# A change to a kernel

A Trainium2 kernel in Tile. Each change is traced through the code before it is run; then its result is given, and at the end why.

## The inputs

From the reference program:

~~~python
D_MODEL = 1024
BATCH = 1
SEQ = 512
DEPTH = 1
CHUNK = 64
Q_BLOCK = 128
DA_HEADS = 4
DA_HEAD_DIM = 64
DA_WIDTH = DA_HEADS * 2 * DA_HEAD_DIM
SB_HEADS = 8
SB_HEAD_DIM = 64
SB_WIDTH = SB_HEADS * SB_HEAD_DIM
MIX_WIDTH = DA_WIDTH + SB_WIDTH
IN_WIDTH = 3 * DA_WIDTH + 3 * SB_WIDTH
REL_BUCKETS = 32
REL_MAX_DIST = 128
N_GROUPS = 4
EXPERTS_PER_GROUP = 8
N_EXPERTS = N_GROUPS * EXPERTS_PER_GROUP
TOP_K = 2
EXPERT_HIDDEN = 512
MOE_BLOCK = 256
EPS = 1e-6
CTX_LEN = 256
GRID_W = 64
FOURIER_GROUPS = 4
FOURIER_GROUP_DIM = 128
FOURIER_WIDTH = FOURIER_GROUPS * FOURIER_GROUP_DIM
MLA_HEADS = 8
QK_NOPE_DIM = 64
QK_ROPE_DIM = 32
V_HEAD_DIM = 64
Q_LORA_RANK = 256
KV_LORA_RANK = 128
MIX_WIDTH_2 = FOURIER_WIDTH + MLA_HEADS * V_HEAD_DIM
KV_COL = FOURIER_WIDTH + Q_LORA_RANK
IN_WIDTH_2 = FOURIER_WIDTH + Q_LORA_RANK + KV_LORA_RANK + QK_ROPE_DIM
D_FF = -(-8 * D_MODEL // (3 * 256)) * 256
ROPE_BASE = 10000.0
NORM_EPS = 1e-6
_drawn_inputs = setup_inputs
def setup_inputs(seed=0):
    out = dict(first_inputs(seed))
    for name, value in second_inputs(seed + 1).items():
        if name != "x":
            out[name + "_2"] = value
    return out
def setup_inputs(seed=0):
    import zlib
    import numpy as np
    out = dict(_drawn_inputs(seed))
    spreads = {}
    factors = {'qn_g': 2.677,
     'kn_g': 3.153,
     'lam_q1': 62.068,
     'sb_out_g': 2.824,
     'b_router_g': 53.608,
     'b_router_e': 6.544,
     'ctx_2': 3.155,
     'g_q_a_2': 8.0,
     'g_kv_a_2': 2.978,
     'lam_k2': 2.77,
     'subln_g': 4.071,
     'g_ffn': 2.86,
     'b_ada_2': 3.83,
     'g_post_mix_2': 4.877,
     'g_pre_ffn_2': 3.261,
     'g_post_ffn_2': 4.54}
    for name, (base, spread) in spreads.items():
        noise = np.random.default_rng([zlib.crc32(name.encode()), seed]).standard_normal(out[name].shape)
        drawn = base * np.exp(spread * noise) if base else spread * noise
        out[name] = __import__('jax').numpy.asarray(drawn.astype(out[name].dtype))
    for name, factor in factors.items():
        out[name] = (out[name] * factor).astype(out[name].dtype)
    return out
~~~

## The kernel

This version passes the check below. Parts that the changes do not touch are left out, as marked.

~~~python
import collections
import contextlib
import itertools
import math
import numpy as np
import concourse.bass as bass
from concourse import mybir
F32 = mybir.dt.float32
F32R = mybir.dt.float32r
BF16 = mybir.dt.bfloat16
I32 = mybir.dt.int32
AF = mybir.ActivationFunctionType
ALU = mybir.AluOpType
AX = mybir.AxisListType
PSUM = bass.MemoryType.PSUM
DRAM = bass.MemoryType.DRAM
P = 128
S = 512
D = 1024
NT = S // P
KD = D // P
EPS = 1e-6
NEG = -1e30
def constants():
# ... lines 25 to 45 left out
    c["rows"] = np.concatenate([
# ... lines 47 to 63 left out
def packed(I):
    c = constants()
    f = lambda a: np.asarray(a).reshape(-1)
    rows = np.zeros((P, P), np.float32)
    r = 0
    for nm, k in ROWS:
        rows[r:r + k] = f(I[nm]).reshape(k, -1) if f(I[nm]).size == k * P else np.tile(f(I[nm]), 2)
        r += k
    sq = c.pop("sq")
    c["sq"] = np.concatenate([sq[:, :P], rows, sq[:, P:]], axis=1)
    c["small"] = np.concatenate(
        [f(I["g_ffn"]).reshape(P, KD), f(I["c_2"]).reshape(P, KD), f(I["c_ctx_2"]).reshape(P, KD), c.pop("tok1"),
         np.concatenate([I["w_router_g"][0].reshape(P, KD, 4), I["w_router_e"][0].reshape(P, KD, 32)],
                        axis=2).reshape(P, -1), c.pop("rows")], axis=1)
# ... lines 78 to 84 left out
NW = 3
# ... lines 86 to 89 left out
PLACES = np.array([next(_small if n == 4 else _large) for n in STEPS for _ in range(n)])
class K:
    def __init__(self, tc, I, out, upto=9):
        self.tc, self.nc, self.I, self.out = tc, tc.nc, I, out
# ... lines 94 to 100 left out
        ):
            self.cp, self.kp, self.sm, self.dp = cp, kp, sm, dp
            pool = lambda nm, bufs=1: tc.tile_pool(name=nm, bufs=bufs, reuse_waits="tile")
            with tc.tile_pool(name="xgp", bufs=2) as self.xp, contextlib.ExitStack() as banks:
# ... lines 105 to 110 stand in the diff
                with pool("wst2", NW2) as self.wp2:
                    with pool("wsp2", 1) as self.sp, pool("p2") as p2:
                        self.phase2(p2)
                    if upto >= 3:
                        with pool("wsp3", 2) as self.sp, pool("p3a") as p:
# ... lines 116 to 121 stand in the diff
                for t in range(NT):
                    self.nc.sync.dma_start(out[t * P:(t + 1) * P, :], self.x[:, t, :])
    @contextlib.contextmanager
    def banks(self):
# ... lines 126 to 130 left out
        ):
            yield
    def name(self, s):
        self.n += 1
        return f"{s}_{self.n}"
# ... lines 136 to 145 left out
    def half(self, i):
        return tuple(self.kp.tile([P, 4, S], F32R, tag=f"{b}{i}", name=self.name(f"{b}{i}")) for b in ("hi", "lo"))
# ... lines 148 to 152 left out
    def xg(self, dt=F32):
        return self.xp.tile([P, 4, 512], dt, tag="xg", name=self.name("xg"))
    def slot(self, dt=F32):
        return self.wp2.tile([P, 2048], dt, tag="w", name=self.name("w"))
    def expert(self, ws, tiles=None):
        out = []
        for i in range(2):
            out.append([])
            for src in ws:
                k, n = src.shape[1], src.shape[2]
                w = tiles.pop(0) if tiles else self.slot()
                w = w.rearrange("p (k n) -> p k n", n=n)
# ... lines 165 to 174 stand in the diff
        return v
    def split(self, src, gain=None, dst=None, eng=None):
        nc = self.nc
        m, n = src.shape
        if dst is None:
            dst = [self.sp.tile([P, 512], F32R, tag=f"w{b}", name=self.name(f"w{b}"))[:m, :n] for b in ("hi", "lo")]
        if gain is not None:
            self.split_to(*dst, src, gain)
            return dst
        hi, lo = dst
        nc.scalar.activation(hi, src, AF.Copy)
        (eng or nc.vector).tensor_tensor(lo, src, hi.bitcast(F32), ALU.subtract)
        return hi, lo
# ... lines 188 to 211 left out
        for _ in range(3):
# ... lines 213 to 219 left out
    def setup(self, win):
        nc, I, cp = self.nc, self.I, self.cp
        cst = cp.tile([P, 2 * P], F32, name="cst")
# ... lines 223 to 229 stand in the diff
        xd(0)
        wd(0)
        wd(1)
# ... lines 233 to 247 left out
    def setup_rest(self):
        nc, I, cp = self.nc, self.I, self.cp
        csq = self.tmp[:, 3584:3840]
# ... lines 251 to 255 left out
        self.identb, self.sbmask, self.tri, self.ones = (cb[:, i * P:(i + 1) * P] for i in range(4))
# ... lines 257 to 263 left out
    def norm_rows(self, src, sq):
        nc = self.nc
        nt = src.shape[1]
        ss = self.sm.tile([P, 16], F32, tag="ss", name=self.name("ss"))
        for t in range(nt):
            nc.scalar.activation(sq[:, :D], src[:, t, :], AF.Square, accum_out=ss[:, t:t + 1])
        return self.rsqrt(ss[:, :nt], 1.0 / D, nt)
    def split_to(self, hi, lo, src, gain):
        nc = self.nc
        nc.scalar.activation(hi, src, AF.Identity, scale=gain)
        nc.vector.scalar_tensor_tensor(lo, src, gain, hi.bitcast(F32), ALU.mult, ALU.subtract)
    def phase1(self, p1):
        nc, I, tc = self.nc, self.I, self.tc
        v, sc, te, gp = nc.vector, nc.scalar, nc.tensor, nc.gpsimd
        T = lambda shape, nm, dt=F32, bufs=1: p1.tile(shape, dt, tag=nm, bufs=bufs, name=self.name(nm))
        win = I["w_in"][0].rearrange("(k p) n -> p k n", p=P)
        w = self.setup(win)
# ... lines 281 to 287 stand in the diff
                ps = self.psum()
                for j in range(4):
                    te.transpose(ps[:, j * P:(j + 1) * P], self.xin[:, t, (4 * i + j) * P:(4 * i + j + 1) * P], self.ident)
                hi, lo = (b[:, :, t * P:(t + 1) * P] for b in halves[i])
                pv = ps.rearrange("p (j q) -> p j q", j=4)
                sc.activation(hi, pv, AF.Copy)
                v.tensor_tensor(lo, pv, hi.bitcast(F32), ALU.subtract)
# ... lines 295 to 314 left out
        for i, f in enumerate((0.125, -0.125)):
# ... lines 316 to 320 left out
        tmp = self.tmp
        oh = tmp[:32, :768]
# ... lines 323 to 327 left out
        bt = tmp[:, 768:1408]
# ... lines 329 to 332 left out
        both = self.kp.tile([P, 2, 4, S], F32, tag="x", name="dak_bias")
# ... lines 334 to 340 left out
        lv = tmp[:, 3204:3460].rearrange("p (i d) -> p i d", i=4)
        nc.sync.dma_start(tmp[:, 3204:3460], I["lams"].to_broadcast([P, 256]))
        ld = T([P, 4], "ld")
        lp = tmp[:, 3460:3524]
        for i in range(2):
            v.tensor_tensor(lp, lv[:, 2 * i, :], lv[:, 2 * i + 1, :], ALU.mult)
            v.tensor_reduce(ld[:, i:i + 1], lp, AX.X, ALU.add)
        sc.activation(ld[:, 2:4], ld[:, 0:2], AF.Exp)
        lam = T([P, 1], "lam")
# ... lines 350 to 365 stand in the diff
                sc.activation(rrow, ps, AF.Copy)
            for k in range(KD):
                wh, wl = self.split(w[:, k, :], gain(k))
                for j in range(4):
                    s = slice(j * P, (j + 1) * P)
                    self.mm3(ac[j], (wh[:, s], wl[:, s]), hx(k), k == 0, k == KD - 1)
# ... lines 372 to 389 stand in the diff
            for k in range(KD):
                wb = self.split(w[:, k, :], gain(k))
                for t in range(NT):
                    s = slice(t * P, (t + 1) * P)
                    self.mm3(ac[t], hx(k, s), wb, k == 0, k == KD - 1)
                    if k == KD - 1:
                        done(t, ac[t])
                yield
        def values(dst):
            return lambda t, a: v.tensor_scalar(dst[t], a, rx[:, t:t + 1], None, ALU.mult)
        def normed(dst, g):
            def done(t, a):
                raw = dst[:, t, :]
# ... lines 403 to 408 left out
                gp.tensor_tensor(sq, raw.rearrange("p (h d) -> p h d", d=64),
# ... lines 410 to 416 left out
                later.append(turn)
# ... lines 418 to 420 left out
        ada = self.ada(T)
        def finish(o, t, nh, put, scale=None):
            dh = 512 // nh
            oc = T([P, 512], "oc")
            if scale is None:
                sc.activation(oc, o, AF.Copy)
            else:
                for h in range(nh):
                    hs = slice(h * dh, h * dh + dh)
                    sc.activation(oc[:, hs], o[:, hs], AF.Copy, scale=scale[:, h:h + 1])
            sq = T([P, 512], "nsq", bufs=2)
            gp.tensor_tensor(sq, oc, oc, ALU.mult)
# ... lines 433 to 435 left out
            gp.tensor_tensor(sq.rearrange("p (h d) -> p h d", h=nh), oc.rearrange("p (h d) -> p h d", h=nh),
# ... lines 437 to 443 left out
        def weighted(o, w, n, vt, cols, bank, vec=False):
# ... lines 445 to 450 left out
            else:
                sc.activation(wt[:, :n], ps[:, :n], AF.Copy)
# ... lines 453 to 455 left out
        gp.memset(ones, 1.0)
        def attention(front, back, end, done, ahead):
            turns = [(t, j) for t in reversed(range(NT)) for j in range(4)]
            todo = collections.defaultdict(list)
            o = None
            u = 0
            while u < len(turns) or any(k >= u for k in todo):
                if u < len(turns):
                    t, j = turns[u]
                    todo[u + ahead].append((t, j, front(t, j)))
                for act in todo[u]:
# ... lines 467 to 473 left out
                    if j == 3:
                        todo[u + DL].append(end(t, o))
                        todo[u + DL].append(lambda t=t: done(t))
                u += 1
                yield
        def sb_front(t, j):
            n = (t + 1) * P
# ... lines 481 to 489 stand in the diff
            for a in range(2):
                g = T([P, S], "g", bufs=3)
                w = wbuf[(8 * t + 2 * j + a) % 8]
                for b, i in ((g, 1), (w, 0)):
# ... lines 494 to 496 left out
                (gp if a else v).tensor_tensor(w[:, :n - 1], w[:, :n - 1], g[:, 1:n], ALU.mult)
                ws.append(w)
            return ws
        def sb_back(t, j, o, ws):
            for a in range(2):
                h = 2 * j + a
                hs = slice(h * 64, h * 64 + 64)
                weighted(o[:, hs], ws[a], (t + 1) * P, sbv, hs, self.accum, a == 0)
        osb = {}
        def pair():
            return [self.sp.tile([P, 512], F32R, tag=f"w{b}", name=self.name(f"o{b}")) for b in ("hi", "lo")]
# ... lines 508 to 513 left out
        def da_front(t, h):
            n = (t + 1) * P
            z = [self.psum() for _ in range(2)]
            for a, r in enumerate(halves):
                te.matmul(z[a][:, :n], daq[r, t, h * P:(h + 1) * P], dak[r, :t + 1, h * P:(h + 1) * P],
                          start=True, stop=True)
# ... lines 520 to 526 stand in the diff
            v.tensor_scalar(st[:, 2:4], st[:, 0:2], -1.0, None, ALU.mult)
            for a in range(2):
                sc.activation(pr[a][:, :n], pr[a][:, :n], AF.Exp, bias=st[:, 2 + a:3 + a],
# ... lines 530 to 535 left out
            v.scalar_tensor_tensor(pr[1][:, :n], pr[1][:, :n], st[:, 7:8], pr[0][:, :n], ALU.mult, ALU.subtract)
# ... lines 537 to 541 left out
            put = lambda s, p: sc.activation(daq[:, t, :].rearrange("p (h q) -> p h q", h=4), p, AF.Identity,
                                             scale=self.cv("subln_g"))
            return finish(o, t, 4, put, nr[t])
# ... lines 545 to 555 stand in the diff
                raw = T([P, S], f"dav{b % 4}")
                nc.sync.dma_start(raw, wo[:, 4 * i + k, cs])
                hi, lo = (w[:, cs] for w in wos[i][k])
                sc.activation(hi, raw, AF.Copy)
                v.tensor_tensor(lo, raw, hi.bitcast(F32), ALU.subtract)
                if b % 2:
                    yield
# ... lines 563 to 565 left out
        def project(t):
            od = pair()
            sc.activation(od[0], daq[:, t, :], AF.Copy)
            v.tensor_tensor(od[1], daq[:, t, :], od[0].bitcast(F32), ALU.subtract)
            for n in range(2):
                cs = slice(n * 512, n * 512 + 512)
                ac = self.accum()
                for k in range(8):
                    ob = osb[t] if k < 4 else od
                    self.mm3(ac, [b[:, k % 4 * P:(k % 4 + 1) * P] for b in ob], [b[:, cs] for b in wos[k < 4][k % 4]],
                             k == 0, k == 7)
                x = self.x[:, t, cs]
                v.tensor_tensor(x, ac, x, ALU.add)
# ... lines 579 to 585 stand in the diff
                    yield
                yield from project(t)
                self.rstd[t] = self.rsqrt1(1.0 / D, st[:, t, 0:1], st[:, t, 1:2])
                route(t, logits(t), self.rstd[t])
                yield
# ... lines 591 to 611 stand in the diff
        for t in range(NT):
# ... lines 613 to 620 stand in the diff
            pass
    def ada(self, T):
        nc, I = self.nc, self.I
        v, sc, te, gp = nc.vector, nc.scalar, nc.tensor, nc.gpsimd
        kp = self.kp
        cs = T([P, KD, 32], "cs")
        gp.memset(cs, 0.0)
# ... lines 628 to 631 left out
        wa = I["w_ada_2"][0].rearrange("(p k) n -> p k n", p=P)
        for c in range(12):
            self.ada_chunk(T, cs, wa, c)
            yield
    def ada_chunk(self, T, cs, wa, c):
# ... lines 637 to 643 stand in the diff
                k = 4 * i + j
                te.matmul(ps[32 * j:32 * j + 32, :], cs[:, k, :], w[:, k, :], start=i == 0, stop=i == 1)
        ev = self.hid()
        sc.activation(ev, ps, AF.Copy)
# ... lines 648 to 650 left out
    def ada_end(self, T):
        nc, kp = self.nc, self.kp
        v, te, gp = nc.vector, nc.tensor, nc.gpsimd
        ra = self.hid().rearrange("p (j c) -> p j c", j=4)[:64]
        for i, n in enumerate((48, 16)):
            gp.dma_start(ra[48 * i:48 * i + n], self.adr[:, i, :n * P].rearrange("j (b p) -> b j p", p=P))
# ... lines 657 to 663 left out
        for i, nm in enumerate(("g_post_mix_2", "g_post_ffn_2")):
# ... lines 665 to 671 left out
        gp.dma_start(self.gm.rearrange("i (k p) -> (i k) p", p=P), gr)
        self.gain = kp.tile([P, 3, KD], F32, name="gain")
        for i, (nm, m) in enumerate((("g_pre_mix_2", 8), ("g_pre_ffn_2", 32), ("g_pre_mix_2", 56))):
# ... lines 675 to 677 left out
    def modulated(self, src, which, dst, tmp):
        nc = self.nc
        v, sc, te, gp = nc.vector, nc.scalar, nc.tensor, nc.gpsimd
        nt = src.shape[1]
        n = nt * P
        for k in range(KD):
            ps = self.accum()
            for t in range(nt):
                te.transpose(ps[:, t * P:(t + 1) * P], src[:, t, k * P:(k + 1) * P], self.ident)
            h = tmp()
            hi, lo = dst(k)
            v.tensor_scalar(h[:, :n], ps[:, :n], self.gain[:, which, k:k + 1], self.shift[which][:, k:k + 1],
                            ALU.mult, ALU.add)
            sc.activation(hi, h[:, :n], AF.Copy)
            gp.tensor_tensor(lo, h[:, :n], hi.bitcast(F32), ALU.subtract)
            yield
    def latent(self, ps, rows, ss, gains, dst):
# ... lines 695 to 697 left out
        nc.vector.tensor_scalar(rows, ps, rs, None, ALU.mult)
        for i, (g, d) in enumerate(zip(gains, dst)):
            tp = self.accum()
            nc.tensor.transpose(tp[:, :P], rows[:, i * P:(i + 1) * P], self.ident)
# ... lines 702 to 707 left out
    def context(self, junk, xv, w, tmp):
        nc = self.nc
        v, sc, te, gp = nc.vector, nc.scalar, nc.tensor, nc.gpsimd
# ... lines 711 to 715 left out
        dst = lambda k: [b[:, k, :] for b in hl]
        yield
        yield from self.modulated(xv, 2, dst, tmp)
        ac = [self.accum() for _ in range(NC)]
        for k in range(KD):
            wb = self.split(w[:, k, :])
            for t in range(NC):
                s = slice(t * P, (t + 1) * P)
                self.mm3(ac[t][:, :160], [d[:, s] for d in dst(k)], wb, k == 0, k == KD - 1)
        yield
        for t in range(NC):
            s = slice(t * P, (t + 1) * P)
            r = tmp()
# ... lines 729 to 731 left out
            yield
    def router_operands(self):
        nc, I = self.nc, self.I
        v, gp = nc.vector, nc.gpsimd
        T = lambda shape, nm, dt=F32: self.cp.tile(shape, dt, name=self.name(nm))
# ... lines 737 to 744 left out
        rows = small[:, 28 + 36 * KD:]
        self.own, self.expert_of, self.slot_of = rows[:, :32], rows[:, 32:33], {4: rows[:, 33:37], 2: rows[:, 37:39]}
# ... lines 747 to 756 left out
    def routing(self):
        nc = self.nc
        v, sc, te, gp = nc.vector, nc.scalar, nc.tensor, nc.gpsimd
        T = lambda shape, nm, dt=F32, bufs=1: self.rp.tile(shape, dt, tag=nm, bufs=bufs, name=self.name(nm))
        tt, ts, stt = v.tensor_tensor, v.tensor_scalar, v.scalar_tensor_tensor
        E = 32
        iota, iota1, desc, g2, wr, br, tok1, _ = self.router
# ... lines 764 to 766 left out
        def logits(t):
            xk = self.x[:, t, :].rearrange("q (p k) -> q k p", k=KD)
            ps = self.psum()
            for i in range(2):
# ... lines 771 to 774 left out
                sc.activation(hT, pt, AF.Copy)
# ... lines 776 to 779 left out
        def route(t, ps, rstd):
            f = st[:, t, 4:]
            pos = iter(range(80))
            def new(n):
                i = next(pos)
                for _ in range(n - 1):
                    next(pos)
# ... lines 787 to 815 left out
            ngm, pg, e2, g1, g2_ = new(1), new(1), new(1), new(1), new(1)
            ex, o2 = new(4), new(8)
            ts(ngm, gm, -1.0, None, ALU.mult)
            sc.activation(ex, L[:, :4], AF.Exp, bias=ngm, accum_out=pg)
            sc.activation(e2, m1, AF.Exp, bias=m2, scale=-1.0)
            stt(g1, e2, 1.0, pg, ALU.add, ALU.mult)
# ... lines 822 to 827 left out
    def phase2(self, p2):
        nc, I, tc = self.nc, self.I, self.tc
        v, sc, te, gp = nc.vector, nc.scalar, nc.tensor, nc.gpsimd
        T = lambda shape, nm, dt=F32, bufs=1: p2.tile(shape, dt, tag=nm, bufs=bufs, name=self.name(nm))
        tt, ts, stt = v.tensor_tensor, v.tensor_scalar, v.scalar_tensor_tensor
        E, CAP = 32, 64
        iota, iota1, desc, g2, wr, br, tok1, _ = self.router
        rt, Ab = self.rt, self.Ab
        first = [0]
        for n in STEPS:
            first.append(first[-1] + n)
        def weights(i):
# ... lines 840 to 845 left out
            for nm in ("w1", "w3", "w2"):
                if i:
                    src = [I[nm][0, bass.ds(e, 1)].rearrange("o (p k) n -> p (o k) n", p=P) for e in es]
                else:
                    src = [I[nm][0, e].rearrange("(p k) n -> p k n", p=P) for e in es]
                if n == 2:
                    out.append(self.expert(src))
                    continue
                kq = src[0].shape[1] // 4
                parts = []
                for q in range(4):
                    parts.append([])
                    for j in range(2):
                        w = self.slot().rearrange("p (e k n) -> p e k n", e=2, k=kq)
                        for e in range(2):
                            nc.sync.dma_start(w[:, e], src[2 * j + e][:, q * kq:(q + 1) * kq, :])
                            parts[q].append(w[:, e])
                out.append(parts)
# ... lines 864 to 867 left out
        def spread(t, rstd):
            if hs[t // 2] is None:
                hs[t // 2] = self.half(1 - t // 2)
            hi, lo = hv(t, 0), hv(t, 1)
            xk = self.x[:, t, :].rearrange("q (p k) -> q k p", k=KD)
            r = lambda b: b.rearrange("q (k p) -> q k p", k=KD)
            sc.activation(r(hi), xk, AF.Copy, scale=rstd)
            if t == 2:
                for h in (slice(0, KD // 2), slice(KD // 2, KD)):
                    xs = T([P, S], "pm").rearrange("q (k p) -> q k p", p=P)
                    gp.tensor_scalar(xs, xk[:, h], rstd, None, ALU.mult)
                    gp.tensor_tensor(r(lo)[:, h], xs, r(hi)[:, h].bitcast(F32), ALU.subtract)
            else:
                stt(r(lo), xk, rstd, r(hi).bitcast(F32), ALU.mult, ALU.subtract)
        def onehot(G, steps, t, src):
            for j, i in enumerate(steps):
                n = STEPS[i]
                c = P // n
                tt(G[:, t, j * P:(j + 1) * P].rearrange("p (e s) -> p e s", e=n),
                   iota1[:, None, :c].to_broadcast([P, n, c]),
                   src[:, t, first[i]:first[i + 1], None].to_broadcast([P, n, c]), ALU.is_equal)
        def gather(xg, G, ks, m):
            for k in ks:
                ps = self.psum()
                for i, (b, t) in enumerate((b, t) for t in range(NT) for b in range(2)):
                    te.matmul(ps[:, :m], hv(t, b)[:, k * P:(k + 1) * P], G[:, t, :m],
                              start=i == 0, stop=i == 2 * NT - 1)
                scaled(xg[:, k, :m], ps[:, :m], k)
        def scaled(dst, ps, k):
            if k % 2:
                sc.activation(dst, ps, AF.Copy, scale=g2[:, k:k + 1])
            else:
                ts(dst, ps, g2[:, k:k + 1], None, ALU.mult)
        def slots(G, steps, src):
# ... lines 902 to 904 left out
            gates = src[:, :, E + p0:E + p0 + n]
            v.tensor_copy(rs[:, :, :n], gates)
            tt(rs[:, :, n:2 * n], gates, rs[:, :, :n].bitcast(F32), ALU.subtract)
# ... lines 908 to 912 left out
            sc.activation(row, ps[:2 * n + 1, :m], AF.Copy)
            yield
# ... lines 915 to 919 left out
            for j, i in enumerate(steps):
# ... lines 921 to 928 left out
            yield gc
# ... lines 930 to 933 left out
        gp.memset(bd, 0.0)
        def sort():
# ... lines 936 to 942 left out
            for i, a in enumerate((key[:, 0], ps[:64, :E])):
# ... lines 944 to 949 left out
            sc.activation(rT, pt[:64, :], AF.Copy)
            yield
            ps = self.psum()
            for i, a in enumerate((self.expert_of, col[:, 1:2])):
# ... lines 954 to 960 left out
            yield
# ... lines 962 to 966 left out
        next(order)
        for t in range(NT):
            spread(t, self.rstd[t])
        def table():
            left = T([P, E], "left")
            tt(left, cnt[:, 1], self.order[2], ALU.subtract)
# ... lines 973 to 988 left out
            tt(f[:, 0], iota[:, :NB], f[:, 0], ALU.subtract)
# ... lines 990 to 1000 left out
        new_xg = lambda: self.xg().rearrange("p a (b s) -> p (a b) s", b=2)
        xg = new_xg()
        acs = [self.accum() for _ in range(4)] + [self.psum() for _ in range(3)]
        acs.append(self.po.tile([P, 512], F32, tag="o", name=self.name("o")))
# ... lines 1005 to 1009 left out
        for k in range(KD):
            scaled(xg[:, k, :P], part(k), k)
        next(order)
        _, gc = slots(G, (0,), rt)
        combine, nx, got, over = [], None, [], []
        N = len(STEPS)
        for i in range(N):
# ... lines 1017 to 1019 left out
            if i == 0 or (j == 0 and ahead):
# ... lines 1021 to 1025 left out
                todo[1].append(lambda s=sl: next(s))
                got = []
                todo[3].append(lambda s=sl, g=got: g.append(next(s)))
            if ahead:
                m = P * len(ahead)
                if i == 0:
                    todo[0].append(lambda x=nx, g=G, m=m: gather(x, g, range(4), m))
                k0 = 4 * j
                todo[2].append(lambda x=nx, g=G, k=k0, m=m: gather(x, g, (k, k + 1), m))
                todo[3].append(lambda x=nx, g=G, k=k0, m=m: gather(x, g, (k + 2, k + 3), m))
            for p, f in zip((0, 1), combine):
                todo[p].append(f)
            if i == 1:
                todo[4].append(lambda: self.ada_end(T))
            if i == 2:
                todo[4].append(lambda: over.extend(table()))
            w1, w3, w2 = weights(i) if i else load
            last = i == N - 1
            if last:
                more = self.next_weights()
                todo[4].append(self.split_next)
            c = 0 if i == 0 else j
            combine = self.expert_step(T, xg, c * P, STEPS[i], P, w1, w3, w2, gc[:, 0, c:c + 1], gc[:, 1, c:c + 1],
# ... lines 1049 to 1052 left out
            if j and not last:
                xg = nx
                gc, = got
        tab, tabi = over
        _, (nb,) = nc.values_load_multi_w_load_instructions(tabi[:, NB:], min_val=0, max_val=NB)
        with tc.For_i(0, nb, 1) as ib:
# ... lines 1059 to 1073 left out
            ts(rv[:, :, 0], rv[:, :, 0], cur[:, 1:2], None, ALU.subtract)
# ... lines 1075 to 1083 left out
            xg = new_xg()
            for k in range(KD):
                ps = self.psum()
                for i, (b, t) in enumerate((b, t) for t in range(NT) for b in range(2)):
                    te.matmul(ps[:, :CAP], hv(t, b)[:, k * P:(k + 1) * P], G[:, t, :CAP],
                              start=i == 0, stop=i == 2 * NT - 1)
                ts(xg[:, k, :CAP], ps[:, :CAP], g2[:, k:k + 1], None, ALU.mult)
            w1, w3, w2 = (self.expert([I[nm][0, bass.ds(ei, 1)].rearrange("o (p k) n -> p (o k) n", p=P)],
                                      more[2 * i:2 * i + 2]) for i, nm in enumerate(("w1", "w3", "w2")))
            for f in self.expert_step(T, xg, 0, 1, CAP, w1, w3, w2, gc[:, 0, :1], gc[:, 1, :1], iota):
# ... lines 1094 to 1112 left out
    def expert_step(self, T, xg, c0, ne, m, w1, w3, w2, gate, tok, iota, todo=()):
        nc = self.nc
        v, sc, te, gp = nc.vector, nc.scalar, nc.tensor, nc.gpsimd
        rows = [slice(m // ne * e, m // ne * (e + 1)) for e in range(ne)]
# ... lines 1117 to 1120 left out
        for i, (w, a) in enumerate(zip((w1, w3), ac)):
            kp = KD // len(w)
            for k in range(KD):
                for e, r in enumerate(rows):
                    te.matmul(a[r, :], xg[:, k, c0 + r.start:c0 + r.stop], w[k // kp][e][:, k % kp, :],
# ... lines 1126 to 1137 left out
        sc.activation(hT[:, :, :m], ps[:, :4 * m].rearrange("p (k s) -> p k s", k=4), AF.Copy)
# ... lines 1139 to 1143 left out
        for k in range(4):
            for n in range(2):
                for e, r in enumerate(rows):
# ... lines 1147 to 1150 left out
        for n in range(2):
            ys.append(self.split(y[n][:m], None, [T([P, S], f"y{b}", F32R)[:m] if n else self.hid(F32R)[:m]
                                                  for b in ("hi", "lo")]))
# ... lines 1154 to 1162 left out
    def phase3(self, u, banks):
        tc = self.tc
        pool = lambda nm: tc.tile_pool(name=nm, bufs=1, reuse_waits="tile")
        with contextlib.ExitStack() as again:
            with pool("mix") as self.pm:
# ... lines 1168 to 1177 left out
                with pool("p3c") as p:
                    y = p.tile([P, NT, D], F32, name="y_mix")
                    ready = self.mix_out(p, y)
                    halves = [self.half(0), self.half(1)]
                    tmp = lambda: p.tile([P, S], F32, tag="h", bufs=2, name=self.name("h"))
                    tiles = [self.normed_tile(1, t, y[:, t, :], halves, tmp) for t in range(NT)]
                    first = self.gate_first(self.picker(halves), tiles, ready)
            with pool("p3d") as p:
                self.ffn(p, self.picker(halves), first)
# ... lines 1187 to 1190 left out
    def project2(self, p):
        nc, I = self.nc, self.I
        v, sc, te, gp = nc.vector, nc.scalar, nc.tensor, nc.gpsimd
        T = lambda shape, nm, dt=F32, bufs=1: p.tile(shape, dt, tag=nm, bufs=bufs, name=self.name(nm))
        tmp = lambda: T([P, S], "h", bufs=2)
        win = I["w_in_2"][0].rearrange("(k p) n -> p k n", p=P)
        rows, xn0, xn1, xc, wc, junk = self.free
        xn = [xn0, xn1]
        rows = rows[:, :NT * 416].rearrange("p (t n) -> p t n", t=NT)
# ... lines 1200 to 1205 left out
        gp.dma_start(self.rope, I["rope"].rearrange("p t (a f) -> p t a f", a=4))
        self.kr = small[:, 28:28 + 6 * 32].rearrange("p (t n) -> p t n", t=6)
        lat = [self.xg(F32R).rearrange("p a s -> p (a s)") for _ in range(2)]
        self.qa = [b[:, :2 * S].rearrange("p (k s) -> p k s", k=2) for b in lat]
        self.kv = [b[:, 2 * S:2 * S + 768] for b in lat]
        halves = [self.half(0), self.half(1)]
        hx = self.picker(halves)
        nt = [self.normed_tile(0, t, xn[t // 2][:, t % 2 * D:t % 2 * D + D], halves, tmp) for t in range(NT)]
        context = self.context(junk[:, :D], xc, wc, tmp)
        ac = [self.accum() for _ in range(NT)]
        later = []
        def finish(t):
            row = rows[:, t, :]
            sc.activation(row, ac[t][:, :416], AF.Copy)
            ss = self.sm.tile([P, 2], F32, tag="ssn", name=self.name("ssn"))
            cols = slice(0, 256), slice(256, 384)
            for i, c in enumerate(cols):
# ... lines 1223 to 1225 left out
            for i, c in enumerate(cols):
# ... lines 1227 to 1236 left out
            later.append(turn)
        for t in (0, 0, 1, 2, 3):
            next(nt[t])
        for t in range(NT):
            for k in range(KD):
                wb = self.wl(k)
                if k == 2 and t < NT - 1:
                    next(nt[t + 1])
# ... lines 1245 to 1247 left out
        for k in range(KD):
# ... lines 1249 to 1254 left out
            for _ in range(3):
                next(context, None)
        for _ in context:
            pass
        u = self.half(1)
        for j in range(4):
            sc.activation(u[0][:, j, :], ac[j], AF.Copy)
            v.tensor_tensor(u[1][:, j, :], ac[j], u[0][:, j, :].bitcast(F32), ALU.subtract)
        return u
    def fourier(self, p, u):
        nc, I = self.nc, self.I
        v, sc, te, gp = nc.vector, nc.scalar, nc.tensor, nc.gpsimd
        T = lambda shape, nm, dt=F32, bufs=1: p.tile(shape, dt, tag=nm, bufs=bufs, name=self.name(nm))
        tmp = self.pm.tile([P, 4096], F32, tag="mix0", name=self.name("dft"))
        db = self.wp.tile([P, 4096], F32R, tag="w", name=self.name("dh"))
        kt = self.big()
        dc = tmp[:, 2048:2304]
        nc.sync.dma_start(dc, I["dft_c"])
        wf = tmp[:, 2304:2816].rearrange("p (g d) -> p g d", g=4)
        nc.sync.dma_start(wf, I["w_fourier_2"][0].rearrange("g c d -> c g d"))
        dt = tmp[:, :2048].rearrange("p (t i n) -> p t i n", t=NT, i=2)
# ... lines 1276 to 1278 left out
        heads = self.heads(0, kt, self.accum, tmp[:, 3328:], tmp[:, 2816:3328])
        for _ in range(4):
            next(heads)
        ab = [T([P, 4, 2, P], f"ab{b}", F32R) for b in range(2)]
        for i in range(2):
# ... lines 1284 to 1286 left out
            sc.activation(ab[0][:, :, i, :], pv, AF.Copy)
            v.tensor_tensor(ab[1][:, :, i, :], pv, ab[0][:, :, i, :].bitcast(F32), ALU.subtract)
# ... lines 1289 to 1291 left out
        for t in range(NT):
            sc.activation(dh[0][:, t], dt[:, t], AF.Copy)
            v.tensor_tensor(dh[1][:, t], dt[:, t], dh[0][:, t].bitcast(F32), ALU.subtract)
        um = [b.rearrange("p j s -> p (j s)").rearrange("p (f t i d) -> p f t i d", f=2, t=NT, i=2)
              for b in self.pair("mix1")]
        def first(g):
            ua = [b[:, g % 2] for b in um]
            for t in range(NT):
# ... lines 1300 to 1304 left out
                sc.activation(ua[0][:, t], pv, AF.Copy)
                v.tensor_tensor(ua[1][:, t], pv, ua[0][:, t].bitcast(F32), ALU.subtract)
# ... lines 1307 to 1309 left out
        for g in range(4):
# ... lines 1311 to 1321 left out
            sc.activation(c1, cs[0][:, :258], AF.Copy)
            f = T([P, S], "f", bufs=1)
            v.tensor_tensor(f[:, :256], c1[:, :256], cs[1][:, :256], ALU.subtract)
            v.tensor_copy(f[:, 256:257], c1[:, 256:257])
            v.tensor_tensor(f[:, 257:][:, ::-1], c1[:, 1:256], cs[1][:, 1:256], ALU.add)
            hi, lo = (b[:, g, :] for b in self.mix[0])
            sc.activation(hi, f, AF.Copy)
            gp.tensor_tensor(lo, f, hi.bitcast(F32), ALU.subtract)
            for _ in range(3):
                next(heads, None)
        for _ in heads:
            pass
    def heads(self, g, kt, bank, wqv, wkv):
        nc, I = self.nc, self.I
        v, sc, te, gp = nc.vector, nc.scalar, nc.tensor, nc.gpsimd
        T = lambda shape, nm, dt=F32, bufs=1: self.ph.tile(shape, dt, tag=nm, bufs=bufs, name=self.name(nm))
# ... lines 1338 to 1345 left out
        def columns(r, dst, s):
# ... lines 1347 to 1350 left out
            sc.activation(dst[0][:96, :, s], pv, AF.Copy)
            v.tensor_tensor(dst[1][:96, :, s], pv, dst[0][:96, :, s].bitcast(F32), ALU.subtract)
# ... lines 1353 to 1355 left out
        for i in range(6 + NT):
            r = T([P, 4, 96], "rows", bufs=2)
            ps = bank()
            if i < 6:
                t, dst = i, kT
# ... lines 1361 to 1364 left out
                gp.tensor_copy(r[:, :, 64:], self.kr[:, t, None, :].to_broadcast([P, 4, 32]))
            else:
                t, dst = i - 6, qT
# ... lines 1368 to 1372 left out
            sc.activation(r[:, :, :64], pv[:, :, :64], AF.Copy)
            if last:
                columns(*last)
            last = r, dst, s
            yield
        columns(*last)
    def rotate(self, dst, src, t, T):
        v = self.nc.vector
        nh = src.shape[1]
# ... lines 1382 to 1385 left out
        for i in range(2):
            v.tensor_tensor(m[2 * i], h(src, i), cos, ALU.mult)
            v.tensor_tensor(m[2 * i + 1], h(src, 1 - i), sin, ALU.mult)
        v.tensor_tensor(h(dst, 0), m[0], m[1], ALU.subtract)
        v.tensor_tensor(h(dst, 1), m[2], m[3], ALU.add)
    def attend2(self, p):
        nc, tc = self.nc, self.tc
        v, sc, te, gp = nc.vector, nc.scalar, nc.tensor, nc.gpsimd
        T = lambda shape, nm, dt=F32, bufs=1: p.tile(shape, dt, tag=nm, bufs=bufs, name=self.name(nm))
# ... lines 1395 to 1400 left out
        ):
# ... lines 1402 to 1415 left out
            def columns(h, sums, e, st):
                v.tensor_copy(sums[:, h:h + 1], st[:, 2:3])
                xs = []
                for c in range(2):
# ... lines 1420 to 1423 left out
                    if c:
                        sc.activation(x, tr[:, :384], AF.Copy)
                    else:
                        v.tensor_copy(x, tr[:, :384])
                    xs.append(x)
                return xs
            def values(j, o, xs):
                for kt in range(6):
                    for a in range(2):
                        te.matmul(o[64 * a:64 * a + 64, j * P:(j + 1) * P], self.vts[kt][:, 2 * j + a, :],
                                  xs[a][kt // 3][:, kt % 3 * P:(kt % 3 + 1) * P], start=kt == 0, stop=kt == 5)
            def end(g, t, o, sums):
                v.reciprocal(sums, sums)
                rb = small().rearrange("p (h d) -> p h d", h=4)
                gp.tensor_copy(rb, sums[:, :, None].to_broadcast([P, 4, 64]))
                def turn():
# ... lines 1440 to 1443 left out
                    hi, lo = (b[:, 2 * g:2 * g + 2, t * P:(t + 1) * P] for b in self.mix[1])
                    r = small()
                    sc.activation(r, ps[:, :256], AF.Copy)
                    v.tensor_tensor(r, o[:, :256], r, ALU.mult)
                    pv = r.rearrange("p (j q) -> p j q", j=2)
                    sc.activation(hi, pv, AF.Copy)
                    gp.tensor_tensor(lo, pv, hi.bitcast(F32), ALU.subtract)
                return turn
            for g in range(2):
                if g:
                    kt, raw = self.big(), self.big()
# ... lines 1455 to 1458 left out
                todo = collections.defaultdict(list)
                xs = []
                for u in range(16 + 8):
                    if u < 16:
                        t, h = divmod(u, 4)
                        todo[u + 2].append((t, h, *front(t, h)))
# ... lines 1465 to 1471 left out
                            sums = self.sm.tile([P, 4], F32, tag="sums", name=self.name("sums"))
# ... lines 1473 to 1492 left out
    def normed_tile(self, which, t, y, dst, tmp):
        nc = self.nc
        v, sc, te, gp = nc.vector, nc.scalar, nc.tensor, nc.gpsimd
        ss = self.sm.tile([P, 2], F32, tag="ssn", name=self.name("ssn"))[:, :1]
        x = self.x[:, t, :]
        sc.activation(y, x, AF.Square, accum_out=ss)
# ... lines 1499 to 1501 left out
        for i in range(2):
# ... lines 1503 to 1514 left out
            hi, lo = (b[:, :, t * P:(t + 1) * P] for b in dst[i])
# ... lines 1516 to 1522 left out
        for _ in range(2):
# ... lines 1524 to 1529 left out
    def mix_out(self, p, y):
        nc, I = self.nc, self.I
        wo = I["w_out_2"][0].rearrange("(k p) n -> p k n", p=P)
        ho = self.picker(self.mix)
        T = lambda shape, nm, dt=F32, bufs=1: p.tile(shape, dt, tag=nm, bufs=bufs, name=self.name(nm))
# ... lines 1535 to 1571 left out
    def ffn(self, p, hx, first):
        nc, I = self.nc, self.I
        v, sc, te, gp = nc.vector, nc.scalar, nc.tensor, nc.gpsimd
        T = lambda shape, nm, dt=F32, bufs=1: p.tile(shape, dt, tag=nm, bufs=bufs, name=self.name(nm))
# ... lines 1576 to 1649 left out
~~~

## The check

Each version is built for the chip and then run in the instruction-level simulator with its race detector on. The run must end, and the outputs must be finite and agree with the reference within bounds. A version can fail by a data race, a semaphore race, a deadlock, NaN or inf, wrong values, a read of memory that it has not written, or a refusal by the build. The simulator fills memory that was never written with NaN and refuses most reads of bytes that still belong to an earlier tile. Tile gives a tile its slot at its first write; tiles of one tag take their slots in the order in which the code first writes them, while other ready work may be reordered; a deadlock over slots is found when the kernel is built.

## Change 1, to the kernel above

~~~diff
--- before.py
+++ after.py
@@ -105,6 +105,7 @@
                 banks.enter_context(self.banks())
                 route = pool("route")
                 self.rp = route.__enter__()
+                self.nbig = {"w": 2, "wa": 1}
                 with (pool("wsp", 3) as self.sp, tc.tile_pool(name="wst", bufs=NW) as self.wp,
                       tc.tile_pool(name="p1", bufs=1) as p1):
                     self.phase1(p1)
@@ -116,6 +117,7 @@
                             u = self.project2(p)
                 route.__exit__(None, None, None)
                 if upto >= 3:
+                    self.nbig = {"w": NW}
                     with pool("wsp4", 3) as self.sp, pool("wst3", NW) as self.wp:
                         self.phase3(u, banks)
             if upto < 3:
@@ -165,10 +167,10 @@
                 self.nc.sync.dma_start(w, src[:, i * k // 2:(i + 1) * k // 2, :])
                 out[i].append(w)
         return out
-    def big(self):
-        return self.wp.tile([P, 4096], F32, tag="w", name=self.name("w"))
-    def chunk(self, src):
-        w = self.big()
+    def big(self, tag="w", dt=F32):
+        return self.wp.tile([P, 4096], dt, tag=tag, bufs=self.nbig[tag], name=self.name(tag))
+    def chunk(self, src, tag="w"):
+        w = self.big(tag)
         k, n = src.shape[1], src.shape[2]
         v = w[:, :k * n].rearrange("p (k n) -> p k n", k=k)
         self.nc.sync.dma_start(v, src)
@@ -223,7 +225,7 @@
         nc.sync.dma_start(cst, I["sq"][:, :2 * P])
         self.ident = cst[:, :P]
         self.xin = self.big().rearrange("p (t d) -> p t d", t=NT)
-        self.tmp = self.big()
+        self.tmp = self.big("wa")
         w = self.big().rearrange("p (k n) -> p k n", k=KD)
         xd = lambda t: nc.sync.dma_start(self.xin[:, t, :], I["x"][0, t * P:(t + 1) * P, :])
         wd = lambda i: nc.sync.dma_start(w[:, 2 * i:2 * i + 2, :], win[:, 2 * i:2 * i + 2, 1024:1536])
@@ -281,7 +283,7 @@
         halves = [self.half(0), self.half(1)]
         hx = self.picker(halves)
         parts = [[self.xg(F32R) for _ in range(2)], [T([P, 4, S], "daq", F32R),
-                                                         T([P, 4, 2, S], "sbq", F32R)[:, :2].rearrange("p j a s -> p (j a) s")]]
+                                                         T([P, 2, 4, S], "sbq", F32R)[:, 0]]]
         gain = lambda k: self.cv("g_attn", k)
         def columns(t):
             for i in range(2):
@@ -350,16 +352,16 @@
         v.tensor_tensor(lam, ld[:, 2:3], ld[:, 3:4], ALU.subtract)
         v.tensor_scalar(lam, lam, 0.8 - 0.6, None, ALU.add)
         halves = [slice(64 * a, 64 * a + 64) for a in range(2)]
-        sbq = T([P, 4, 2, S], "sbq", F32R)
-        klo = self.xg(F32R)
+        sbq = T([P, 2, 4, S], "sbq", F32R)
+        sbk = [T([P, 4, S], "sbk", F32R), self.xg(F32R)]
         sbv = self.xg()
         sbv = [sbv[:, t, :] for t in range(NT)]
         daq = T([P, 4, S], "daq")
-        def proj_cols(c, dst, lo, twice):
+        def proj_cols(c, dst, scaled):
             w = self.chunk(win[:, :, c * 512:(c + 1) * 512])
             ac = [self.accum() for _ in range(4)]
-            if twice:
-                rrow = T([P, S], "g", bufs=3)
+            if scaled:
+                rrow = T([P, S], "p", bufs=4)
                 ps = self.psum()
                 for t in range(NT):
                     te.matmul(ps[:, t * P:(t + 1) * P], rx[:, t:t + 1].to_broadcast([P, P]), self.ident, start=True, stop=True)
@@ -372,18 +374,12 @@
                 yield
             for j in range(4):
                 t = ac[j]
-                if twice:
-                    t = T([P, S], "g", bufs=3)
+                if scaled:
+                    t = T([P, S], "p", bufs=4)
                     v.tensor_tensor(t, ac[j], rrow, ALU.mult)
-                d, l = dst(j), lo(j)
-                his = [b[r] for b, r in zip(d, halves)]
-                for r, hi in zip(halves, his):
-                    sc.activation(hi, t[r], AF.Copy)
-                for r, hi in zip(halves, his):
-                    v.tensor_tensor(l[r], t[r], hi.bitcast(F32), ALU.subtract)
-                for a in range(2):
-                    o = halves[1 - a]
-                    gp.dma_start(d[a][o], (d[a] if twice else l)[halves[a]])
+                hi, lo = (b[:, j, :] for b in dst)
+                sc.activation(hi, t, AF.Copy)
+                v.tensor_tensor(lo, t, hi.bitcast(F32), ALU.subtract)
         def proj_rows(c, done):
             w = self.chunk(win[:, :, c * 512:(c + 1) * 512])
             ac = [self.accum() for _ in range(4)]
@@ -481,9 +477,9 @@
             s = slice(t * P, n)
             z = [self.psum() for _ in range(2)]
             nk = max(n, 256)
-            for a, r in enumerate(halves):
-                te.matmul(z[a][:, :nk], sbq[:, j, a, s], sbk[j][a][:, :nk], start=True, stop=False)
-                te.matmul(z[a][:, :nk], sbq[r, j, a, s], klo[r, j, :nk], start=False, stop=False)
+            for i, (x, y) in enumerate(((0, 0), (1, 0), (0, 1))):
+                for a, r in enumerate(halves):
+                    te.matmul(z[a][:, :nk], sbq[r, x, j, s], sbk[y][r, j, :nk], start=i == 0, stop=False)
             for a in range(2):
                 te.matmul(z[a][:, s], self.identb, self.sbmask, start=False, stop=True)
             ws = []
@@ -520,7 +516,7 @@
             pr = []
             st = self.sm.tile([P, 8], F32, tag="st", name=self.name("st"))
             for a in range(2):
-                p = T([P, S], f"sb{'qk'[a]}{h}")
+                p = T([P, S], "pg"[a], bufs=4 - a)
                 v.tensor_tensor_reduce(p[:, :n], z[a][:, :n], bias[h][:, 384 - t * P:], 1.0, -3e38,
                                        ALU.add, ALU.max, st[:, a:a + 1])
                 pr.append(p)
@@ -545,11 +541,11 @@
         wo = I["w_o"][0].rearrange("(k p) n -> p k n", p=P)
         wos = [None, None]
         def out_weights():
-            big = lambda: self.wp.tile([P, 4096], F32R, tag="w", name=self.name("wo")).rearrange("p (k n) -> p k n", k=4)
+            big = lambda tag: self.big(tag, F32R).rearrange("p (k n) -> p k n", k=4)
             rows = lambda b: [b[:, k] for k in range(4)]
-            wos[1] = list(zip(rows(big()), rows(big())))
+            wos[1] = list(zip(rows(big("w")), rows(big("w"))))
             lo = [b[:, 2 * k:2 * k + 2, :].rearrange("p a s -> p (a s)") for b in self.half(1) for k in range(2)]
-            wos[0] = list(zip(rows(big()), lo))
+            wos[0] = list(zip(rows(big("wa")), lo))
             blocks = [(i, k, n) for i in (1, 0) for k in range(4) for n in range(2)]
             for b, (i, k, n) in enumerate(blocks):
                 cs = slice(n * 512, n * 512 + 512)
@@ -579,7 +575,6 @@
                 sc.activation(T([P, S], "nsq", bufs=2), x, AF.Square, accum_out=st[:, t, n:n + 1])
                 yield
         def outputs():
-            yield from ada
             yield from out_weights()
             for t in reversed(range(NT)):
                 while t not in ready:
@@ -591,21 +586,18 @@
         self.rstd = [None] * NT
         ada = self.ada(T)
         da = attention(da_front, da_back, da_end, lambda t: None, 2)
-        sbk = []
-        def sbk_cols(j):
-            sbk.append([T([P, S], f"sb{'qk'[a]}{j}", F32R) for a in range(2)])
-            return sbk[j]
+        chunks = ((3, 7), (3, 7), (2, 6), (1, 4, 7), (1, 4, 7))
         for i, steps in enumerate((
                 proj_rows(0, normed(daq, "qn_g")), proj_rows(1, normed(dak, "kn_g")),
-                proj_cols(3, lambda j: [sbq[:, j, a, :] for a in range(2)],
-                          lambda j: T([P, S], "g", F32R, bufs=3) if j < 3 else T([P, S], "oc", F32R), False),
-                proj_rows(5, values(sbv)), proj_cols(4, sbk_cols, lambda j: klo[:, j, :], True))):
+                proj_cols(3, [sbq[:, i] for i in range(2)], False),
+                proj_rows(5, values(sbv)), proj_cols(4, sbk, True))):
             for k, _ in enumerate(steps):
                 if k > 2 and later:
                     later.popleft()()
                 if i > 1 and not later:
                     next(da, None)
-            next(ada)
+                if k in chunks[i]:
+                    next(ada)
         for _ in da:
             pass
         self.x = self.kp.tile([P, NT, D], F32, tag="x", name="x_sb")
@@ -613,8 +605,6 @@
             nc.sync.dma_start(self.x[:, t, :], I["x"][0, t * P:(t + 1) * P, :])
         wbuf = [b[:, i, :].bitcast(F32) for b in self.half(0) for i in range(4)]
         fill = outputs()
-        for _ in range(3):
-            next(fill)
         for _ in attention(sb_front, sb_back, sb_end, ready.add, 3):
             next(fill, None)
         for _ in fill:
@@ -637,7 +627,7 @@
         nc, I = self.nc, self.I
         v, sc, te, gp = nc.vector, nc.scalar, nc.tensor, nc.gpsimd
         ba = self.cols[:, self.col["b_ada_2"]:self.col["b_ada_2"] + 48]
-        w = self.chunk(wa[:, :, c * 512:(c + 1) * 512])
+        w = self.chunk(wa[:, :, c * 512:(c + 1) * 512], "wa")
         ps = self.accum()
         for i in range(2):
             for j in range(4):
~~~

### Trace

1. Inventory, in diff order.
 - `nbig`: 2 slots for tag "w" and 1 for "wa" in phase 1; `{"w": NW}` before phase 3.
 - `big`/`chunk` take a tag, and `big` a dtype.
 - `self.tmp` moves to "wa".
 - The `parts` view of "sbq" becomes `[P,2,4,S][:, 0]`.
 - `sbq` is relaid as [hi/lo, pair, token]. `sbk` is a new tile "sbk" plus an xg tile; `klo` goes.
 - `proj_cols` writes plain hi/lo and drops the gpsimd DMAs. `rrow` and `t` move from "g" to "p" (4 slots).
 - `sb_front` issues three K=64 products per head instead of K=128 plus K=64.
 - `da_front` uses "p" (4) and "g" (3) instead of eight single-slot tags.
 - `out_weights` takes two "w" and one "wa".
 - `outputs` no longer drains `ada`; the projection loop does, at chosen k. The three early `next(fill)` go.
 - `ada_chunk` loads into "wa".

2. Space. Old tags: sbq 16 KiB, eight sbq0..sbk3 tiles of 2 KiB = 16 KiB, g 3 × 2 KiB = 6 KiB; sum 38 KiB per partition. New: sbq 16, sbk 8, p 4 × 2 = 8, g 6; sum 38 KiB. The wst pool was 3 × 16 KiB and is 2 + 1 slots of 16 KiB. No growth, so a no-space refusal has no source here.

3. Slots in "w". First writes: xin, w of `setup`, then chunks 0, 1, 3, 5, 4, then two output-weight tiles. With two slots chunk 0 waits for one of the earlier tiles, xin or `w`. The later projections read neither xin nor `w`. Chunk 1 waits for the other of these two, and chunks 3, 5 and 4 each wait for the chunk two projections back. No tile waits for a later one.

4. Slots in "wa": tmp, 12 ada chunks, then the `wos[0]` tile. Does tmp end before chunk 0 is needed? Its printed readers (`oh`, `bt`, `lv`, `lp`) all precede the projections and need nothing from `ada`. Each ada chunk frees after its eight matmuls.

5. Is `ada` fully run? Both projection generators yield once per k, 8 times. `chunks` has 2+2+2+3+3 = 12 entries, the largest 7. The first `next(ada)` does the memset and chunk 0; the twelfth does chunk 11 and stops at its yield, after which the loop has nothing left. All 12 chunks of adaLN are written, as `ada_end` needs.

6. PSUM: can `ada` in the middle of a projection deadlock? `acs = [self.accum() for _ in range(4)] + [self.psum() for _ in range(3)]` plus "o" suggests 4 + 3 + 1 = 8 banks, so the projection's `ac` holds all four accum slots. At i=0, k=3, ada's `ps` is a fifth accum tile. It waits until an `ac` is read at k=7. The matmuls for k=4..7 use `wb` from `split` and hx; neither comes from `ada`, so they are ready work that may pass the waiting ada matmuls. `ac` frees through `done`, then `ps` gets a bank, then the next projection's four. The chunk at k=7 follows `done` in `proj_rows`.

7. The same in `proj_cols(4)`, chunks 1, 4, 7. `ac` frees only after `t` in tag "p" is written, and those tiles follow the DA tiles of "p" in code order. So a DA instruction that needed an accum bank or a `hid` tile behind ada's `ev` would close a cycle. The printed DA lines take `self.psum()`, "p", "g", `sm`, "oc" and "nsq". `weighted` has its bank as a parameter and only the sb call shows `self.accum`; the DA call's bank is left out. Nothing printed makes the cycle, and it stays the main residual risk.

8. "g" in DA: `stt` puts the difference in `pr[1]`, a "g" tile, which appears to live until the back turn two later (`ahead` is 2). Front u=2 writes the third tile before back u=0 reads the first; front u=3 then takes the slot freed by back 0. Three suffice. `pr[0]` is last seen in that `stt`, so "p" turns over each front.

9. "p" in `proj_cols(4)`: `rrow` is held throughout, leaving three. DA needs one at a time, with slack. In the tail t0, t1, t2 fill the rest; t3 is `ac[3]*rrow`, so it must not need rrow's slot. Slots come from a free pool, and t0's frees after its `lo` subtract, which does not depend on t3. No cycle.

10. Bytes of `sbq`: `dst=[sbq[:, i] for i in range(2)]`, with `b[:, j, :]` writing [128,512] for j = 0..3, hi in 0 and lo in 1. All 2×4×512 columns are written. `sbk[0]` and `sbk[1]` are filled alike. The old tile "sbq" from `parts` holds one slot and must release before the tail of projection 3; Tile orders this. The two xg slots go to `sbv` (projection 5) and `sbk[1]` (projection 4) once the `parts` pair is done.

11. Operands. In the unscaled case `t` is PSUM and `hi` SBUF, so VectorE has one PSUM input; otherwise both are SBUF at partition 0. GpSimd is not involved. The removed DMAs filled opposite halves that no new line reads.

12. `sb_front`, t=3: s = 384:512, nk=512. For a=1, `sbq[64:128, x, j, s]` and `sbk[y][64:128, j, :512]` both start at partition 64. Rows 64a..64a+63 of `ac[j]` are head 2j+a, which `sb_back` also uses as `h`. At t=0, nk=256, and those columns are written. The sum hi·hi + lo·hi + hi·lo equals the old K=128 product (hi and lo against duplicated hi) plus hi·klo.

13. PSUM rule: the Trainium skill's PSUM page says different row tiles may not write one bank at the same time. Interleaved a=0 and a=1 write separate tiles `z[0]` and `z[1]`, thus separate banks. The mask matmul spans all rows, sharing row groups with both predecessors, and matmuls start and complete in program order. `start` is set only at i=0 per bank, so no later clear wipes a partial sum.

14. `fill`: out_weights gives 8 yields for 16 blocks, so `project(3)` now begins earlier and fewer `osb` pairs wait for the three "w" split slots. Project still follows `out_weights`, and `ready` still gates each t. "dav" raw tiles and `half(1)` are reused after the projections and DA are done, as their data dependences require.

15. Later phases: default tag "w" with 3 slots matches `wst3` with NW = 3, and fourier's direct tile "w" uses the pool's 3. Phase 1's only printed direct `wp.tile` was replaced by `big`.

16. Weighing. No fault found in bytes, values or operands. The riskiest new access is ada's accum tile in mid-projection; the k=4..7 matmuls, independent of `ada`, release the banks it waits for. A hidden DA use of accum or `hid` would turn this into a build-time deadlock, the main alternative. The forecast is a pass.

Verdict before the run: it passes the check (chance of passing: 80 in 100).

### Result

The version passed the check.

## Why change 1 passed

A near version failed with a data race:

~~~text
PsumBankConflict: PSUM bank conflict (core 0): PE WRITE(ps_409_1993) and the earlier PE WRITE(ps_409_1993) both use PSUM bank 6, partitions 0-31, and nothing orders them: the earlier instruction is PE instruction #871 and engine PE is only synchronized with PE instructions through #851. PSUM collision: two Tensor Engine matmuls from different row tiles (stationary operands at SBUF partitions 0 and 64, tiling mode 64x128) write the same PSUM bank quadrant (partitions 0-127 and 0-127) without ordering. The PE array runs different row tiles of one tiling mode concurrently; on trn2 this is NRT error 1004 (PSUM_COLLISION) at 4 or more fp32 columns per matmul and silently wrong sums at 1-2 columns [cut]
~~~

From that version to this one:

~~~diff
--- before.py
+++ after.py
@@ -481,8 +481,6 @@
                 for a, r in enumerate(halves):
                     te.matmul(z[a][:, :nk], sbq[r, x, j, s], sbk[y][r, j, :nk], start=i == 0, stop=False)
-            for i in range(2):
-                for a in range(2):
-                    r = halves[i ^ a]
-                    te.matmul(z[a][:, s], self.identb[r], self.sbmask[r], start=False, stop=i == 1)
+            for a in range(2):
+                te.matmul(z[a][:, s], self.identb, self.sbmask, start=False, stop=True)
             ws = []
             for a in range(2):
~~~

The place most open to failure is `sb_front`, where all products, not the `klo` one alone, now have K=64 and share the array by row tile. For head `a` all three use `sbq[r, x, j, s]` with `r = halves[a]`, so these products write `z[0]` only from partitions 0-63 and `z[1]` only from 64-127. These are two `psum()` tiles, so two banks. The mask is then added by `te.matmul(z[a][:, s], self.identb, self.sbmask, ...)` over all 128 rows.

The near version split that mask with `r = halves[i ^ a]`. For `a=0`, `i=0` uses partitions 0-63 and `i=1` uses 64-127, both into `z[0]`; for `a=1` the order is reversed. The second half therefore comes from a different row tile than the other half and the three products. The message reports this: stationary operands at partitions 0 and 64, mode 64x128, one bank, nothing ordering them. It does not name the source lines; the second mask half against the first, or against a product, is the likely pair.

The deciding rule comes from the message and the Trainium skill's PSUM page: different row tiles of one tiling mode may not write one bank quadrant at the same time. The full-height mask is not another 64-row tile of that mode. The pass shows that the checker accepts it; it was not run on a chip.

The trace in hindsight. Step 13 decided it: each bank gets one row tile, and "The mask matmul spans all rows". Its added reason, "matmuls start and complete in program order", cannot carry the step, since the near version was issued in program order too and still conflicted; separate banks and the full-height mask do the work. The last step ranked `ada`'s accum tile as riskiest and did not rank the row tiles.

Step 4's list of tmp's printed users omits `csq = self.tmp[:, 3584:3840]`. The counts 38 KiB, 12 chunks, 8 yields and 16 blocks recount correctly.

Steps 6, 7 and 8 rested on left-out lines (four accum slots, the DA back's bank, the lifetime of `pr`), and step 9 on the free pool. The result settles their doubts for this build.

To carry over. When a matmul is cut to 64 rows, list for each PSUM bank the start partition of every stationary operand that writes it: two 64-row tiles of one tiling mode into one bank quadrant need ordering beyond issue order, so accumulate each bank from a single row tile or add the shared term at full height.
